# A change to a kernel

A Trainium2 kernel in raw Bass. Each change is traced through the code before it is run; then its result is given, and at the end why.

## The inputs

From the reference program:

~~~python
D_MODEL = 1024
BATCH = 1
SEQ = 256
DEPTH = 2
BRANCH_WIDTH = 512
N_BRANCHES = 3
SWA_Q_HEADS = 8
SWA_KV_HEADS = 2
SWA_GROUP = SWA_Q_HEADS // SWA_KV_HEADS
SWA_HEAD_DIM = BRANCH_WIDTH // SWA_Q_HEADS
WINDOW = 128
N_BUCKETS = 32
MAX_DISTANCE = 128
CONV_CHANNELS = BRANCH_WIDTH
CONV_WIDTH = 31
MLA_HEADS = 8
MLA_Q_RANK = 256
MLA_KV_RANK = 128
MLA_NOPE_DIM = 64
MLA_ROPE_DIM = 32
MLA_V_DIM = BRANCH_WIDTH // MLA_HEADS
ROPE_THETA = 10000.0
Q_BLOCK = 128
D_FF = 4 * D_MODEL
EPS = 1e-6
NEG_INF = -1e30
IN_SPLIT_SIZES = (
    SWA_Q_HEADS * SWA_HEAD_DIM,
    SWA_KV_HEADS * SWA_HEAD_DIM,
    SWA_KV_HEADS * SWA_HEAD_DIM,
    2 * CONV_CHANNELS,
    MLA_Q_RANK,
    MLA_KV_RANK,
    MLA_ROPE_DIM,
    N_BRANCHES * D_MODEL,
)
IN_COLS = sum(IN_SPLIT_SIZES)
IN_SPLIT_POINTS = tuple(sum(IN_SPLIT_SIZES[: i + 1]) for i in range(len(IN_SPLIT_SIZES) - 1))
GRID_W = 64
CTX_LEN = 256
RET_HEADS = 4
RET_DK = 128
RET_DV = 128
RET_CHUNK = 128
NA_HEADS = 8
def setup_inputs(seed=0):
    out = dict(first_inputs(seed))
    for name, value in second_inputs(seed + 1).items():
        if name != "x":
            out[name + "_2"] = value
    return out
def setup_inputs(seed=0):
    import zlib
    import numpy as np
    out = dict(_drawn_inputs(seed))
    spreads = {}
    factors = {'swa_sinks': 7.705,
     'g_q_norm': 8.0,
     'g_kv_norm': 4.817,
     'b_dw': 2.871,
     'b_conv_ln': 5.753,
     'ctx_2': 3.421,
     'b_mod_2': 5.042,
     'ab_log_decay_2': 28.64,
     'ab_rpb_2': 64.0,
     'pool_scale_2': 5.812,
     'moe_b_r1_2': 40.706,
     'moe_b_r2_2': 46.406}
    for name, (base, spread) in spreads.items():
        noise = np.random.default_rng([zlib.crc32(name.encode()), seed]).standard_normal(out[name].shape)
        drawn = base * np.exp(spread * noise) if base else spread * noise
        out[name] = jnp.asarray(drawn.astype(out[name].dtype))
    for name, factor in factors.items():
        out[name] = (out[name] * factor).astype(out[name].dtype)
    return out
~~~

## The kernel

This version passes the check below. Parts that the changes do not touch are left out, as marked.

~~~python
from contextlib import ExitStack
import numpy as np
import concourse.bass as bass
from concourse import mybir
F32 = mybir.dt.float32
F32R = mybir.dt.float32r
I32 = mybir.dt.int32
ALU = mybir.AluOpType
ACT = mybir.ActivationFunctionType
AX = mybir.AxisListType
P = 128
T = 256
D = 1024
KT = D // P
# ... lines 15 to 26 left out
EXPERTS, GROUPS, PER_GROUP = 32, 4, 8
RET = 4
GRID = 64
# ... lines 30 to 33 left out
MOD_CHUNKS = 12
# ... lines 35 to 61 left out
GROUP_OF = 4
TURNS = EXPERTS // GROUP_OF
SLOTS = 64
MAX_ROUNDS = T // SLOTS
# ... lines 66 to 79 left out
PARAM, N_PARAM = columns([
    ("g_final", KT), ("g_mix", 2 * KT), ("g_mlp", 2 * KT), ("g_q", 2 * 2), ("g_kv", 2),
    ("w_dw", 2 * CT * TAPS), ("b_dw", 2 * CT), ("g_conv", 2 * CT), ("b_conv", 2 * CT),
    ("cond", KT * 2), ("b_mod", 2 * 48), ("ln_g", 4 * KT), ("ln_b", 4 * KT), ("pool_scale", KT),
    ("sinks", 2 * HEADS), ("rel_bias", N_BUCKETS * HEADS), ("log_decay", 2 * RET),
# ... lines 85 to 91 stand in the diff
    ("axial_cos", T), ("axial_sin", T)])
def bucket_thresholds():
    n = np.arange(0, 4096)
    nf = np.maximum(n, 16).astype(np.float32)
    large = 16 + (np.log(nf / np.float32(16)) / np.float32(np.log(8.0)) * np.float32(16)).astype(np.int32)
    b = np.where(n < 16, n, np.minimum(large, 31))
    return [int(np.argmax(b >= k)) for k in range(1, N_BUCKETS)]
def shape_constants():
    p = np.arange(P)
    c = np.zeros((P, N_CONST), np.float32)
    def put(name, v):
        a, b = CONST[name]
        c[:, a:b] = v
    put("ident", np.eye(P))
    put("ones", 1.0)
    put("mask_cur", np.where(p[None, :] <= p[:, None], 0.0, NEG))
    put("mask_prev", np.where(p[None, :] > p[:, None], 0.0, NEG))
    put("lower", p[None, :] <= p[:, None])
# ... lines 110 to 115 stand in the diff
    put("na_mask", np.where((kc >= w0) & (kc < w0 + 16), 0.0, NEG))
    freq = np.exp(np.float32(-np.log(10000.0)) * np.arange(16, dtype=np.float32) / np.float32(16))
    put("rope_freq", freq[p % 16][:, None])
    put("rope_sign", np.where(p % 32 < 16, -1.0, 1.0)[:, None])
    token = p[:, None] + P * np.arange(2)[None, :]
    put("sum4", p[:, None] % 32 == np.arange(2 * MOD_CHUNKS)[None, :])
    put("left_f", T - 1 - token)
    put("left_b", token)
    put("rank4", np.tile(np.arange(GROUPS, 0, -1), 2)[None, :])
    put("rank8", np.tile(np.arange(PER_GROUP, 0, -1), 2)[None, :])
# ... lines 126 to 142 left out
    band = np.zeros((P, 4, 2, T), np.float32)
# ... lines 144 to 150 left out
class Signals:
# ... lines 152 to 155 left out
    def sem(self, kind):
        if kind not in self.sems:
            self.sems[kind] = self.stack.enter_context(self.nc.semaphore(kind))
        return self.sems[kind]
    def give(self, ins, kind, *key):
        assert self.owner.setdefault(kind, self.engine) == self.engine, f"{kind}: one engine raises a semaphore"
        self.count[kind] = self.count.get(kind, 0) + 1
        if key:
            self.at[(kind, *key)] = (kind, self.count[kind])
        ins.then_inc(self.sem(kind), 1)
        return self.count[kind]
    def note(self, event, kind, value):
        self.at[event] = (kind, value)
    def of(self, *event):
        if self.counted:
            return self.counted[event]
        return self.at.get(event, ("not_counted_yet", 1))
    def wait(self, eng, *event):
        kind, value = self.of(*event)
        eng.wait_ge(self.sem(kind), value)
    def value(self, *event):
        kind, value = self.of(*event)
        assert kind == event[0] or not self.counted, f"{event}: raised as {kind}"
        return value
    def base(self, kind, value=None):
# ... lines 181 to 183 left out
def two_blocks_kernel(nc, stream, experts, tokens, ctx_tokens, params, consts, consts2, pool_band, positions,
                      na_bias, out, counted):
    stack = ExitStack()
    with stack:
        def sb(name, shape, dt=F32):
            return stack.enter_context(nc.sbuf_tensor(name, shape, dt))
        S = Signals(nc, stack, counted)
# ... lines 191 to 202 left out
        stat = sb("stat", [P, 2, 512])
        small = sb("small", [P, 384])
        par = sb("par", [P, N_PARAM])
        con = sb("con", [P, N_CONST])
        pos_i = sb("pos_i", [P, T + 2], I32)
        norm_cols = sb("norm_cols", [P, 3, 4 * KT])
        banks = [stack.enter_context(nc.psum_tensor(f"bank{i}", [P, 512], F32)) for i in range(4)]
        sums = [stack.enter_context(nc.psum_tensor(f"sums{i}", [P, 512], F32)) for i in range(4)]
        def prm(name, i=0, n=1):
            a = PARAM[name][0] + i
            return par[:, a:a + n]
        def cst(name, i=0, n=None):
            a, b = CONST[name]
            return con[:, a + i:(b if n is None else a + i + n)]
# ... lines 217 to 236 left out
        PL = carve(arena, [("band", 8, T), ("rows", 4, 2 * T)])
# ... lines 238 to 249 left out
        M, MS = carve(wide, m_spec), carve(split["wide"], m_spec)
        m2_spec = [("place", 2, GROUP_OF * SLOTS), ("weighted", 2, GROUP_OF * 2 * SLOTS), ("y_low", 512)]
        M2, M2S = (carve(v.rearrange("p a b -> p (a b)"), m2_spec) for v in (scratch, split["scratch"]))
        rows_low = split["smax"][:, 2:6, :]
# ... lines 254 to 258 left out
        weight_of = smax[:, 0, 0:64].rearrange("p (t e) -> p t e", t=2)
        member = smax[:, 0, 64:128].rearrange("p (t e) -> p t e", t=2)
        rank = smax[:, 0, 128:192].rearrange("p (t e) -> p t e", t=2)
        rounds_i = sb("rounds", [P, 2], I32)
# ... lines 263 to 265 left out
        def rounds_of(eng, i):
            S.wait(eng, "rounds", i)
            return eng.value_load(rounds_i[0:1, 0:1], min_val=1, max_val=MAX_ROUNDS)
# ... lines 269 to 293 left out
        def open_bank(pe, *fill):
            b = fills["n"] % 4
            last = fills["free"][b]
            if last is not None:
                S.wait(pe, "read", *last)
            S.note(("bank", *fill), "bank", b)
            fills["free"][b] = fill
            fills["n"] += 1
            return banks[b]
        def open_side(pe, *fill):
            b = side_fills["n"] % 4
            last = side_fills["free"][b]
            if last is not None:
                S.wait(pe, "read", *last)
# ... lines 308 to 310 left out
            return sums[b]
        def filled(ins, *fill):
            S.give(ins, "filled", *fill)
        def take(eng, *fill):
            S.wait(eng, "filled", *fill)
            return bank_of(*fill)
        def read(kind, value, *fill):
            S.note(("read", *fill), kind, value)
        @block.sync
        def _(sp):
            S.engine = "sync"
            def load_chunk(n, frees=None):
# ... lines 323 to 329 stand in the diff
                    for q in range(EXPERT_CHUNKS * GROUP_OF):
                        e, t = q // EXPERT_CHUNKS, q % EXPERT_CHUNKS
                        if t == 1 and not (first and e < 2):
                            continue
                        if first and i and q == EXPERT_RING - 1:
                            S.wait(sp, "chunk_used", C_POOL)
                        if not first or e >= 2:
                            sp.wait_ge(S.sem(f"moe{i}_{FREED_BY[t]}"), it * 4 + (e - 1))
                        n = i * EXPERTS * EXPERT_CHUNKS + q
                        src = experts[bass.ds(turn_no * 12 + n, 1), :, :].rearrange("a p c -> p (a c)")
                        sp.dma_start(expert_slots[q % EXPERT_RING], src)\
                          .then_inc(S.sem(f"moe{i}_landed{q % EXPERT_RING}"), 16)
                if i == 0:
                    S.wait(sp, "chunk_used", C_POOL - 1)
# ... lines 344 to 346 left out
                S.wait(sp, "rounds", i)
# ... lines 348 to 352 left out
            sp.dma_start(con[:, :], consts).then_inc(S.sem("consts_landed"), 16)
            sp.dma_start(x[:, :, :], tokens).then_inc(S.sem("tokens_landed"), 16)
            sp.dma_start(par[:, :], params).then_inc(S.sem("params_landed"), 16)
            n = 0
            while n < N_CHUNKS:
# ... lines 358 to 360 left out
                if mlp:
                    kind, done = S.of("mlp_done_base", mlp[0])
                    with sp.Fori(0, MLP_CHUNKS // 4 - 1) as i:
                        for j in range(4):
                            sp.wait_ge(S.sem("mlp_chunk_done"), i * 4 + (done + j + 1))
# ... lines 366 to 373 left out
            for b in range(4):
                h_pair_ready(sp, 1, 1, b)
                sp.dma_start(out[:, 2 * b:2 * b + 2, :], x[:, 2 * b:2 * b + 2, :]).then_inc(S.sem("stored"), 16)
            sp.wait_ge(S.sem("stored"), 4 * 16)
        @block.gpsimd
        def _(pool):
# ... lines 380 to 389 left out
            pool.dma_start(PL["band"], pool_band.rearrange("p (a b) -> p a b", a=8)).then_inc(S.sem("band_landed"), 16)
        @block.tensor
        def _(pe):
# ... lines 393 to 398 left out
            def product(dst, terms, first=True):
                for i, (a, b) in enumerate(terms):
                    mm = pe.matmul(dst, a, b, start=(first and i == 0), stop=(i == len(terms) - 1))
                return mm
# ... lines 403 to 416 left out
            def transposed(dst, src):
                return pe.transpose(dst, src, ident)
# ... lines 419 to 496 left out
            def open_attended(l, pair):
                b = 1 + 2 * (pair % 2)
                if pair >= 2:
                    S.wait(pe, "read", "y", l, pair - 2)
# ... lines 501 to 527 left out
            def to_model(src, chunk_at, wait_for, *fill):
                for i in range(4):
# ... lines 530 to 535 left out
                    bank = open_bank(pe, *fill, i)
                    for j in range(2):
                        c = (column_pair_from + j) * P
                        mm = product(bank[:, j * T:(j + 1) * T], [(w[:, k, c:c + P], src(k)) for k in range(KT)])
                    filled(mm, *fill, i)
                    used_with(n, *S.at[("filled", *fill, i)])
            def zero_sums(*read_by):
                if read_by:
# ... lines 544 to 550 stand in the diff
                for b in range(4):
                    if fills["free"][b] is not None:
                        S.wait(pe, "read", *fills["free"][b])
            def mlp(l):
                n0 = chunk_mlp(l)
                banks_free()
                fb, rb, db = S.base("filled"), S.of("mlp_hidden_base", l)[1], S.base("mlp_chunk_done")
                S.note(("mlp_filled_base", l), "filled", fb)
                S.note(("mlp_done_base", l), "mlp_chunk_done", db)
                lb = S.of("mlp_low_base", l)[1]
                def three(dst, w_hi, w_lo, v_hi, v_lo, start, stop):
                    pe.matmul(dst, w_hi, v_hi, start=start, stop=False, skip_group_check=True)
                    pe.matmul(dst, w_hi, v_lo, start=False, stop=False, skip_group_check=True)
# ... lines 564 to 575 left out
                    mm.then_inc(S.sem("filled"), 1)
# ... lines 577 to 793 left out
            def na_weigh(u):
# ... lines 795 to 798 left out
                if u == 0:
                    for b in range(2):
                        S.wait(pe, "read", *side_fills["free"][b])
# ... lines 802 to 811 left out
            def out_half(c, half, buf):
                n = C_ABOUT + c
                hi, lo = ab_weights(n, half, buf)
                for i in range(2):
                    if c == 0:
                        bank = sums[2 + i]
                        if half == 0:
                            S.wait(pe, "read", *side_fills["free"][2 + i])
# ... lines 820 to 845 left out
            def layer_norm_sums(i, s):
                bank = open_bank(pe, "sum", "post", i, s)
                for b in range(4):
                    pe.wait_ge(S.sem("added"), S.value("added", i, s, b))
# ... lines 850 to 852 left out
                bank = open_bank(pe, "sum2", "post", i, s)
                for b in range(4):
                    pe.wait_ge(S.sem("post_squares"), S.value("post_squares", i, s, b))
                    for k in (2 * b, 2 * b + 1):
# ... lines 857 to 885 stand in the diff
                    ins.then_inc(S.sem(f"moe{i}_{kind}"), 1)
                def landed(it, q):
                    raised(f"landed{q % EXPERT_RING}", it, 16 * (q // EXPERT_RING + 1), 32)
                    return expert_slots[q % EXPERT_RING]
                def gather(buf, j, bank):
                    for a in range(2):
                        k = 2 * j + a
                        c = (k % 4) * P
                        mm = product(bank[:, a * T:(a + 1) * T],
                                     [(MS["by_token"][:, t, k * P:(k + 1) * P], place_split[buf][:, t, :]) for t in range(2)]
                                     + [(rows_low[:, 2 * t + k // 4, c:c + P], place_split[buf][:, t, :]) for t in range(2)])
                    give(mm, "gather_done")
                def gate_up(it, e, buf):
# ... lines 899 to 909 left out
                def turn(it, e, buf):
                    raised("hidden", it, e + 1, 4)
                    for j in range(2):
                        transposed(banks[1][:, j * P:(j + 1) * P], M["hidden"][:, j * P:(j + 1) * P])
                    for t in range(2):
                        mm = transposed(banks[1][:, T + t * P:T + (t + 1) * P],
                                        weighted_at[buf][:, t, 2 * e * SLOTS:2 * (e + 1) * SLOTS])
                    give(mm, "turn_done")
                def down(it, e):
                    raised("turned", it, e + 1, 4)
                    w = landed(it, 3 * e + 2).rearrange("p (k c) -> p k c", k=4)
                    for k in range(4):
                        at = (k % 2) * P + (k // 2) * 64
                        for half in range(2):
# ... lines 924 to 936 stand in the diff
                        if not last:
                            if e == 0:
                                raised("placed", it, 2, 1)
                            raised("gather_kept", it, 4 + e, 4)
                            gather(1 - buf, e, banks[3])
                        turn(it, e, buf)
                        raised("y_kept", it, e + 1, 4)
                        spread((e + 1) % 2)
                        down(it, e)
                rounds = rounds_of(pe, i)
# ... lines 947 to 963 stand in the diff
            moe(0)
            layer_norm_sums(0, 1)
            w = chunk(C_POOL)[:, 0:2048].rearrange("p (g k c) -> p g k c", g=4, k=2)
            def pool_rows(g):
                h_pair_ready(pe, 0, 1, g)
                bank = open_bank(pe, "pool_rows", g)
                for t in range(2):
                    mm = product(bank[:, t * T:(t + 1) * T],
                                 [(h[:, 2 * g + k, t * P:(t + 1) * P], w[:, g, k, :]) for k in range(2)])
                filled(mm, "pool_rows", g)
            def pool_band_of(g):
# ... lines 975 to 982 stand in the diff
            pool_rows(1)
            pool_band_of(0)
            pool_rows(2)
            pool_band_of(1)
# ... lines 987 to 991 left out
            moe(1)
            layer_norm_sums(1, 1)
        @block.scalar
        def _(act):
# ... lines 996 to 1016 left out
            def copy_mod(l):
                S.wait(act, "mod_product", l, MOD_CHUNKS - 1)
# ... lines 1019 to 1032 left out
            def turned(l, u, n):
# ... lines 1034 to 1048 left out
            def block_1(l):
# ... lines 1050 to 1109 left out
                def high(i, j, part):
                    slot = (n0 + j) % RING
                    act.wait_ge(S.sem(f"slot_landed{slot}"), i * 16 + 16 * ((n0 + j) // RING + 1))
                    if j or not isinstance(i, int) or i:
                        act.wait_ge(S.sem("filled" if part == 0 else "mlp_chunk_done"),
                                    i * 4 + ((fb if part == 0 else db) + j - 1))
                    act.activation(HI[("up", "down")[part]][:, j % 2, :], ring[:, slot, 2048 * part:2048 * part + 2048],
                                   ACT.Copy).then_inc(S.sem("mlp_high"), 1)
                def step(i, last=False):
                    for j in range(4):
# ... lines 1120 to 1122 left out
                        act.wait_ge(S.sem("filled"), i * 4 + (fb + j + 1))
                        act.wait_ge(S.sem("mlp_hidden"), i * 4 + (hb + j - 1))
                        act.activation(hid[:, j % 2, :], banks[j][:, :], ACT.Relu).then_inc(S.sem("relued"), 1)
# ... lines 1126 to 1224 left out
            for u in range(16 + 3):
# ... lines 1226 to 1231 left out
                if 2 <= u < 18:
                    turned("na", u - 2, 512)
                if u == 4:
                    ab_high(C_ABOUT + 1, 0, 0, (C_ABOUT, 0))
                if u >= 3 and (u - 3) % 4 == 3:
                    pair = (u - 3) // 4
                    S.wait(act, "filled", "y", "na", pair)
                    S.give(act.activation(Y_HIGH[:, 4 + pair, :], sums[pair % 2][:, T * (pair // 2):T * (pair // 2) + T], ACT.Copy),
# ... lines 1240 to 1254 stand in the diff
                    src = experts[bass.ds(turn_no * 12 + n, 1), :, :].rearrange("a p c -> p (a c)")
                    act.dma_start(expert_slots[q % EXPERT_RING], src)\
                       .then_inc(S.sem(f"moe{i}_landed{q % EXPERT_RING}"), 16)
                def turn(it, g, last=False):
                    for e in range(GROUP_OF):
                        act.wait_ge(S.sem(f"moe{i}_up_done"), it * 4 + (e + 1))
                        act.activation(M["silu"], banks[0][:, 0:T], ACT.Silu).then_inc(S.sem(f"moe{i}_silued"), 1)
                        if e < 2:
                            load_up(g, e + 2)
                        elif not last:
                            load_up(g + 1, e - 2)
                        act.wait_ge(S.sem(f"moe{i}_turn_done"), it * 4 + (e + 1))
                        act.activation(M["turned"][:, e % 2, 0:T], banks[1][:, 0:T], ACT.Copy)\
                           .then_inc(S.sem(f"moe{i}_turned"), 1)
                        act.activation(smax[:, 1, T:2 * T], banks[1][:, T:2 * T], ACT.Copy,
                                       accum_out=slot_weight[:, e % 2:e % 2 + 1]).then_inc(S.sem(f"moe{i}_weight_summed"), 1)
                        act.wait_ge(S.sem(f"moe{i}_down_done"), it * 4 + (e + 1))
                        act.wait_ge(S.sem(f"moe{i}_weight_summed"), it * 4 + (e + 1))
                        act.activation(MS["y"], banks[2][:, :], ACT.Copy, scale=slot_weight[:, e % 2:e % 2 + 1])\
                           .then_inc(S.sem(f"moe{i}_y_high"), 1)
                S.wait(act, "rounds", i)
# ... lines 1276 to 1286 left out
            def post_norm(i, s):
# ... lines 1288 to 1291 left out
                last = (i, s) == (1, 1)
                for b in range(3):
                    act.wait_ge(S.sem("scaled_by_root"), S.value("scaled_by_root", i, s, b))
                    for k in (2 * b, 2 * b + 1):
                        if last:
                            ins = act.activation(x[:, k, :], x[:, k, :], ACT.Identity, scale=prm("ln_g", 3 * KT + k),
                                                 bias=prm("ln_b", 3 * KT + k))
                        else:
# ... lines 1300 to 1313 stand in the diff
            post_norm(1, 0)
            moe(1)
            post_norm(1, 1)
        @block.vector
        def _(dve):
            S.engine = "vector"
            def link(ins):
                n = S.give(ins, "dve_step")
                dve.wait_ge(S.sem("dve_step"), n)
            def done(ins, *fill):
                read("dve_read", S.give(ins, "dve_read"), *fill)
# ... lines 1325 to 1353 left out
            def first_steps():
# ... lines 1355 to 1363 left out
                c1 = 6.28125
# ... lines 1365 to 1522 left out
            def block_1(l):
# ... lines 1524 to 1607 left out
                def low(i, j, part):
                    slot = (n0 + j) % RING
                    dve.wait_ge(S.sem("mlp_high"), i * 8 + (wb + 2 * j + part + 1))
# ... lines 1611 to 1857 left out
            def scale_x():
                v = flat(x[:, :, :])
                link(dve.tensor_scalar(v, v, float(ALPHA), None, ALU.mult))
            def residual(i, s, j, bank_for, kind, gate=None):
                for b in range(4):
                    bank, fill = bank_for(b)
                    for q in range(2):
                        k = 2 * b + q
                        g = gate(k) if gate else modv(i, j, k)
                        ins = dve.scalar_tensor_tensor(out=x[:, k, :], in0=bank[:, q * T:(q + 1) * T], scalar=g,
                                                       in1=x[:, k, :], op0=ALU.mult, op1=ALU.add)
                    n = S.give(ins, "added", i, s, b)
                    if fill:
                        read("added", n, *fill)
                dve.wait_ge(S.sem("added"), S.count["added"])
# ... lines 1873 to 1882 left out
            def one_hot(dst, vals, top, rank, tmp, tmp1, n):
                link(dve.tensor_reduce(top, vals, AX.X, ALU.max))
                link(dve.tensor_tensor(tmp, vals, top.unsqueeze(2).to_broadcast([P, 2, n]), ALU.is_ge))
                link(dve.tensor_tensor(tmp, tmp, rank, ALU.mult))
                link(dve.tensor_reduce(tmp1, tmp, AX.X, ALU.max))
                link(dve.tensor_tensor(dst, tmp, tmp1.unsqueeze(2).to_broadcast([P, 2, n]), ALU.is_equal))
            def route(i):
                r = smax[:, 1, 0:256]
                def piece(a, *dims):
                    v = r[:, a:a + int(np.prod(dims))]
                    return v.rearrange("p (a b) -> p a b", a=dims[0]) if len(dims) == 2 else v
                lg, tmp4, oh4 = piece(0, 2, 36), piece(72, 2, 4), piece(80, 2, 4)
                m4, c4, gate = piece(88, 2), piece(90, 2), piece(92, 2)
# ... lines 1896 to 1901 stand in the diff
                m = S.give(ins, "dve_read")
                read("dve_read", m, "router", i)
                dve.wait_ge(S.sem("dve_read"), m)
                g = lg[:, :, 0:4]
                one_hot(oh4, g, m4, cst("rank4").rearrange("p (a b) -> p a b", a=2), tmp4, c4, GROUPS)
                S.give(dve.tensor_tensor(small[:, 0:8].rearrange("p (a b) -> p a b", a=2), g,
                                         m4.unsqueeze(2).to_broadcast([P, 2, 4]), ALU.subtract), "router_shifted", i)
                for t in range(2):
                    ins = dve.tensor_tensor(prod[:, t], lg[:, t, 4:36].rearrange("p (g e) -> p g e", g=4),
                                            oh4[:, t].unsqueeze(2).to_broadcast([P, 4, 8]), ALU.mult)
                link(ins)
                link(dve.tensor_reduce(le, prod.rearrange("p t g e -> p t e g"), AX.X, ALU.add))
                rank8 = cst("rank8").rearrange("p (a b) -> p a b", a=2)
                one_hot(oh1, le, m1, rank8, tmp8, c1, PER_GROUP)
                link(dve.scalar_tensor_tensor(out=le, in0=oh1, scalar=-3e38, in1=le, op0=ALU.mult, op1=ALU.add))
                one_hot(oh2, le, m2, rank8, tmp8, c1, PER_GROUP)
                S.give(dve.tensor_tensor(small[:, 8:10], m2, m1, ALU.subtract), "top_shifted", i)
                link(dve.tensor_tensor(tmp8, oh1, oh2, ALU.add))
                by_group = "p (g e) -> p g e"
                for t in range(2):
                    ins = dve.tensor_tensor(member[:, t, :].rearrange(by_group, g=4),
                                            tmp8[:, t].unsqueeze(1).to_broadcast([P, 4, 8]),
                                            oh4[:, t].unsqueeze(2).to_broadcast([P, 4, 8]), ALU.mult)
                give_link(ins, "members", i)
                def keep_low(t, half):
                    dve.wait_ge(S.sem("rows_high"), S.value("rows_high", i, t, half))
                    bank = bank_of("rows", i, t, half)
# ... lines 1929 to 1952 stand in the diff
                fullest, more = small[:, 10:11], small[:, 12:14]
                n = S.give(dve.tensor_reduce(fullest, bank[:, 64:96], AX.X, ALU.max), "dve_read")
                read("dve_read", n, "rank", i)
                dve.wait_ge(S.sem("dve_read"), n)
                link(dve.tensor_scalar(flat2(rank), flat2(rank), -1.0, None, ALU.add))
                link(dve.tensor_scalar(small[:, 16:16 + MAX_ROUNDS], cst("full"), fullest, None, ALU.is_lt))
                link(dve.tensor_reduce(more[:, 0:1], small[:, 16:16 + MAX_ROUNDS], AX.X, ALU.add))
# ... lines 1960 to 1967 stand in the diff
                        ranks = rank[:, t, bass.ds(g * 4, 4)].unsqueeze(2).to_broadcast(four)
# ... lines 1969 to 1974 stand in the diff
                        w = weight_of[:, t, bass.ds(g * 4, 4)].unsqueeze(2).unsqueeze(3).to_broadcast(twice)
                        at = place_split[buf][:, t, :].bitcast(F32).rearrange("p (e s) -> p e s", e=GROUP_OF).unsqueeze(2)
                        ins = dve.tensor_tensor(weighted_at[buf][:, t, :].rearrange("p (e a s) -> p e a s", e=GROUP_OF, a=2),
                                                at.to_broadcast(twice), w, ALU.mult)
                def keep_gathered(it, j, buf, bank):
                    dve.wait_ge(S.sem(f"moe{i}_gather_done"), it * 4 + (j + 1))
                    dve.tensor_copy(flat2(gathered[buf][:, 2 * j:2 * j + 2, :]), bank[:, :])\
                       .then_inc(S.sem(f"moe{i}_gather_kept"), 1)
# ... lines 1983 to 1988 stand in the diff
                           .then_inc(S.sem(f"moe{i}_hidden"), 1)
                        if not last:
                            keep_gathered(it + 1, e, 1 - buf, banks[3])
                        dve.wait_ge(S.sem(f"moe{i}_weight_summed"), it * 4 + (e + 1))
                        dve.tensor_scalar(MS["turned"][:, e % 2, T:2 * T], banks[1][:, T:2 * T], 0.0, None, ALU.is_gt)\
                           .then_inc(S.sem(f"moe{i}_slots_turned"), 1)
                        dve.wait_ge(S.sem(f"moe{i}_y_high"), it * 4 + (e + 1))
# ... lines 1996 to 2008 stand in the diff
                    experts_of(rnd * TURNS + (TURNS - 2), TURNS - 2, 0)
                    experts_of(rnd * TURNS + (TURNS - 1), TURNS - 1, 1, last=True)
# ... lines 2011 to 2019 stand in the diff
                bank = take(dve, "pool_rows", g)
                read("pool_rows_kept", S.give(dve.tensor_copy(PL["rows"][:, g, :], bank[:, :]), "pool_rows_kept", g), "pool_rows", g)
            for k in range(KT):
                ins = dve.tensor_tensor(small[:, 8 + k:9 + k], prm("pool_scale", k), modv(1, 2, k), ALU.mult)
            link(ins)
            dve.wait_ge(S.sem("x_scaled"), S.value("x_scaled", 0, 1))
            def pool_bank(b):
                fill = ("pool", b)
                return take(dve, *fill), fill
            residual(1, 0, 2, pool_bank, None, gate=lambda k: small[:, 8 + k:9 + k])
            post_norm(1, 0)
            moe(1)
# ... lines 2032 to 2037 left out
def pack_weights(a):
    out = np.zeros((N_CHUNKS, P, CW), np.float32)
    def put(n, v, at=0):
        v = v.reshape(P, -1)
        out[n, :, at:at + v.shape[1]] = v
    r = np.arange
    for l in range(LAYERS):
        w = by_partition(a["w_in"][l])
        pe = 2176 + r(32)
        tiles = []
# ... lines 2048 to 2072 left out
        for half in range(2):
# ... lines 2074 to 2087 left out
    for half in range(2):
# ... lines 2089 to 2100 left out
def pack_params(a):
    out = np.zeros((P, N_PARAM), np.float32)
    def put(name, v):
        i, j = PARAM[name]
        out[:, i:j] = v
# ... lines 2106 to 2123 left out
        half, qc = p // GRID, p % GRID
# ... lines 2125 to 2127 left out
def layout(inputs):
# ... lines 2129 to 2131 left out
    c, c2, band = shape_constants()
# ... lines 2133 to 2145 left out
    ins = {}
    for name, (shape, dtype) in shapes.items():
        ins[name] = nc.dram_tensor(f"in_{name}", shape, mybir.dt.from_np(dtype), kind="ExternalInput").ap()
# ... lines 2149 to 2158 left out
        ins, out = program(nc, shapes)
# ... lines 2160 to 2163 left out
~~~

## The check

Each version is built for the chip and then run in the instruction-level simulator with its race detector on. The run must end, and the outputs must be finite and agree with the reference within bounds. A version can fail by a data race, a semaphore race, a deadlock, NaN or inf, wrong values, a read of memory that it has not written, or a refusal by the build. The simulator fills memory that was never written with NaN and refuses most reads of bytes that still belong to an earlier tile. The race detector takes semaphore waits and drains, with what follows from them, as order. Queue order serves between TensorE's matmuls and transposes, except in the row-tile case below; on another engine it does not order a compute instruction's write after an earlier compute instruction's read, whatever the distance. It also counts as data races, when nothing orders them, two engines on one PSUM bank and 32-partition quadrant, reads included; two matmuls from different row tiles of one tiling mode into one bank and quadrant; and two Pool instructions in which different Q7 cores both read or both write the same 16 partitions, the cores being counted from each operand's start partition. A wait on an engine's compute instruction covers its earlier compute instructions. Most reads of SBUF or PSUM bytes last written under another tensor's name are refused, padding included.

## Change 1, to the kernel above

~~~diff
--- before.py
+++ after.py
@@ -85,7 +85,7 @@
     ("b_router", 2 * 36), ("w_router", 2 * KT * 36)])
 CONST, N_CONST = columns([
     ("ident", P), ("ones", P), ("mask_cur", P), ("mask_prev", P), ("lower", P),
-    ("swap64", P), ("before", P), ("slot_no", SLOTS), ("full", MAX_ROUNDS), ("na_mask", GRID), ("rope_freq", 1), ("rope_sign", 1), ("sum4", 2 * MOD_CHUNKS), ("left_f", 2), ("left_b", 2),
+    ("swap64", P), ("fold64", 36), ("before", P), ("slot_no", SLOTS), ("full", MAX_ROUNDS), ("na_mask", GRID), ("rope_freq", 1), ("rope_sign", 1), ("sum4", 2 * MOD_CHUNKS), ("left_f", 2), ("left_b", 2),
     ("rank4", 2 * GROUPS), ("rank8", 2 * PER_GROUP)])
 CONST2, N_CONST2 = columns([
     ("dist_f", 384), ("dist_b", 384), ("diag", 384), ("dec_f", T), ("dec_b", T),
@@ -110,6 +110,7 @@
     put("before", p[:, None] < p[None, :])
     put("slot_no", np.arange(SLOTS)[None, :])
     put("full", SLOTS * np.arange(MAX_ROUNDS)[None, :])
+    put("fold64", p[:, None] % 64 == np.arange(36)[None, :])
     put("swap64", (p[:, None] + 64) % P == p[None, :])
     qc, kc = (p % GRID)[:, None], np.arange(GRID)[None, :]
     w0 = np.clip(qc - 8, 0, GRID - 16)
@@ -323,7 +324,7 @@
                 if n >= RING:
                     S.wait(sp, "chunk_used", slot_before(n))
                 if n == C_POOL:
-                    S.wait(sp, "moe_summed", 0)
+                    S.wait(sp, "moe_summed", 0, 1)
                 sp.dma_start(ring[:, slot_of(n), :], stream[n]).then_inc(S.sem(f"slot_landed{slot_of(n)}"), 16)
             def load_experts(i):
                 def turn(it, turn_no, first=False):
@@ -544,7 +545,7 @@
                     S.wait(pe, *read_by)
                 zero = S_zero
                 for b in range(4):
-                    mm = pe.matmul(sums[b][:, :], zero, con[:, 0:512], start=True, stop=False, skip_group_check=True)
+                    mm = pe.matmul(sums[b][:, 0:2], zero, con[:, 0:2], start=True, stop=False, skip_group_check=True)
                 return mm
             S_zero = small[:, 256:384]
             def banks_free():
@@ -857,29 +858,38 @@
                         mm = pe.matmul(bank[:, 0:T], ones, scratch[:, k, :], start=(k == 0), stop=(k == KT - 1))
                 filled(mm, "sum2", "post", i, s)
             def moe(i):
-                bank = open_bank(pe, "router", i)
                 for b in range(4):
                     h_pair_ready(pe, i, 0, b)
                     for k in (2 * b, 2 * b + 1):
-                        for t in range(2):
-                            mm = pe.matmul(bank[:, t * 64:t * 64 + 36], h[:, k, t * P:(t + 1) * P],
-                                           prm("w_router", (i * KT + k) * 36, 36), start=(k == 0 and t == 0),
-                                           stop=(k == KT - 1), skip_group_check=True)
+                        a = 64 * (k % 2)
+                        mm = pe.matmul(sums[k % 2][a:a + 36, 0:T], prm("w_router", (i * KT + k) * 36, 36), h[:, k, :],
+                                       start=(k < 2), stop=(k >= KT - 2))
+                        if k >= KT - 2:
+                            filled(mm, "router_rows", i, k % 2)
+                def rows(t, half):
+                    bank = open_bank(pe, "rows", i, t, half)
+                    for k in range(4):
+                        mm = transposed(bank[:, k * P:(k + 1) * P], h[:, 4 * half + k, t * P:(t + 1) * P])
+                    filled(mm, "rows", i, t, half)
+                rows(0, 0)
+                for part in range(2):
+                    pe.wait_ge(S.sem(f"router_kept{part}"), S.value(f"router_kept{part}", i))
+                S.note(("bank", "router", i), "bank", 7)
+                bank = sums[3]
+                for t in range(2):
+                    mm = product(bank[:, t * 64:t * 64 + 36], [(stat[0:100, 0, T + t * P:T + (t + 1) * P], cst("fold64")[0:100])])
                 filled(mm, "router", i)
-                for t in range(2):
-                    for half in range(2):
-                        bank = open_bank(pe, "rows", i, t, half)
-                        for k in range(4):
-                            mm = transposed(bank[:, k * P:(k + 1) * P], h[:, 4 * half + k, t * P:(t + 1) * P])
-                        filled(mm, "rows", i, t, half)
-                zero_sums("added", 0, i, 3)
+                rows(1, 0)
+                rows(0, 1)
+                rows(1, 1)
                 S.wait(pe, "members", i)
-                bank = open_bank(pe, "rank", i)
+                S.note(("bank", "rank", i), "bank", 6)
+                bank = sums[2]
                 product(bank[:, 0:32], [(cst("before"), member[:, 0, :])])
                 product(bank[:, 32:64], [(ones, member[:, 0, :]), (cst("before"), member[:, 1, :])])
                 filled(product(bank[:, 64:96], [(ones, member[:, 0, :]), (ones, member[:, 1, :])]), "rank", i)
-                pe.wait_ge(S.sem("rows_low"), S.value("rows_low", i, 1, 1))
-                banks_free()
+                zero_sums("read", "rank", i)
+                first_banks = [S.of("bank", "rows", i, t, half)[1] for half in range(2) for t in range(2)]
                 def raised(kind, it, add, per_turn):
                     pe.wait_ge(S.sem(f"moe{i}_{kind}"), it * per_turn + add)
                 def give(ins, kind):
@@ -924,13 +934,16 @@
                             mm = pe.matmul(banks[2][64 * half:64 * half + 64, :], M["turned"][:, e % 2, at:at + 64],
                                            w[:, k, 512 * half:512 * half + 512], start=(k == 0), stop=(k == 3))
                     give(mm, "down_done")
-                def spread(before):
+                def spread(before, last=False):
                     for m in range(4):
                         for part in (MS["y"], M2S["y_low"]):
                             for n in (m, m + 4):
                                 a, c = 64 * (n // 4), m * P
-                                pe.matmul(sums[n // 2][:, (n % 2) * T:(n % 2 + 1) * T], part[a:a + 64, c:c + P],
-                                          MS["turned"][a:a + 64, before, T:2 * T], start=False, stop=False, skip_group_check=True)
+                                mm = pe.matmul(sums[n // 2][:, (n % 2) * T:(n % 2 + 1) * T], part[a:a + 64, c:c + P],
+                                               MS["turned"][a:a + 64, before, T:2 * T], start=False,
+                                               stop=(last and part is M2S["y_low"]), skip_group_check=True)
+                        if last and m % 2 == 1:
+                            S.give(mm, "moe_summed", i, m // 2)
                 def experts_of(it, buf, last=False):
                     for e in range(GROUP_OF):
                         gate_up(it, e, buf)
@@ -947,17 +960,16 @@
                 with pe.Fori(0, rounds) as rnd:
                     raised("placed", rnd, 1, TURNS)
                     for j in range(4):
-                        gather(0, j, banks[3 - j])
+                        if j % 2 == 0:
+                            pe.wait_ge(S.sem("rows_low"), S.value("rows_low", i, 1, j // 2))
+                        gather(0, j, banks[first_banks[j]])
                     with pe.Fori(0, TURNS // 2 - 1) as g:
                         for b in range(2):
                             experts_of(rnd * TURNS + g * 2 + b, b)
                     experts_of(rnd * TURNS + (TURNS - 2), 0)
                     experts_of(rnd * TURNS + (TURNS - 1), 1, last=True)
                 pe.wait_ge(S.sem(f"moe{i}_y_kept"), rounds * EXPERTS + 1)
-                spread(1)
-                for b in range(4):
-                    mm = pe.matmul(sums[b][:, :], S_zero, con[:, 0:512], start=False, stop=True, skip_group_check=True)
-                S.give(mm, "moe_summed", i)
+                spread(1, last=True)
                 fills["n"] = 0
                 fills["free"] = [None] * 4
             layer_norm_sums(0, 0)
@@ -975,8 +987,9 @@
                 pe.wait_ge(S.sem("pool_rows_kept"), S.value("pool_rows_kept", g))
                 bank = open_bank(pe, "pool", g)
                 for j in range(2):
-                    mm = product(bank[:, j * T:(j + 1) * T],
-                                 [(PL["rows"][:, g, t * T + j * P:t * T + (j + 1) * P], PL["band"][:, 2 * g + t, :]) for t in range(2)])
+                    for t, (c0, c1) in enumerate(((0, P + 8), (P - 8, T))):
+                        mm = pe.matmul(bank[:, j * T + c0:j * T + c1], PL["rows"][:, g, t * T + j * P:t * T + (j + 1) * P],
+                                       PL["band"][:, 2 * g + t, c0:c1], start=(j == 0 and t == 0), stop=True, skip_group_check=True)
                 filled(mm, "pool", g)
             pe.wait_ge(S.sem("band_landed"), 16)
             pool_rows(0)
@@ -1240,15 +1253,23 @@
                            "y_high", pair)
             ab_high(C_ABOUT + 1, 1, 0, (C_ABOUT + 1, 0))
             def moe(i):
-                for t in range(2):
-                    for half in range(2):
-                        bank = take(act, "rows", i, t, half)
-                        S.give(act.activation(MS["by_token"][:, t, 512 * half:512 * half + 512], bank[:, :], ACT.Copy),
-                               "rows_high", i, t, half)
+                def rows_high(t, half):
+                    bank = take(act, "rows", i, t, half)
+                    S.give(act.activation(MS["by_token"][:, t, 512 * half:512 * half + 512], bank[:, :], ACT.Copy),
+                           "rows_high", i, t, half)
+                S.wait(act, "filled", "router_rows", i, 1)
+                S.give(act.activation(stat[64:100, 0, T:2 * T], sums[1][64:100, 0:T], ACT.Copy), "router_kept1", i)
+                scale_x(i, 0, range(0, 2))
+                rows_high(0, 0)
+                scale_x(i, 0, range(2, 4))
+                rows_high(1, 0)
+                rows_high(0, 1)
+                rows_high(1, 1)
                 S.wait(act, "router_shifted", i)
                 S.give(act.activation(small[:, 0:8], small[:, 0:8], ACT.Exp), "router_exps", i)
                 S.wait(act, "top_shifted", i)
                 S.give(act.activation(small[:, 8:10], small[:, 8:10], ACT.Exp), "top_exps", i)
+                scale_x(i, 0, range(4, KT))
                 def load_up(turn_no, e):
                     q = EXPERT_CHUNKS * e + 1
                     n = i * EXPERTS * EXPERT_CHUNKS + q
@@ -1300,14 +1321,16 @@
                             ins = act.activation(h[:, k, :], x[:, k, :], ACT.Identity, scale=norm_col(i, s, "h_gain", k),
                                                  bias=norm_col(i, s, "h_shift", k))
                     S.give(ins, "h_act", i, s, b)
-                if last:
-                    return
-                for k in range(KT):
+                if s and not last:
+                    scale_x(i, s, range(KT))
+            def scale_x(i, s, tiles):
+                for k in tiles:
                     if k == 6:
                         act.wait_ge(S.sem("h_dve"), S.value("h_dve", i, s))
                     ins = act.activation(x[:, k, :], x[:, k, :], ACT.Identity, scale=norm_col(i, s, "x_gain", k),
                                          bias=norm_col(i, s, "x_shift", k))
-                S.give(ins, "x_scaled", i, s)
+                    if k == KT - 1:
+                        S.give(ins, "x_scaled", i, s)
             post_norm(0, 0)
             moe(0)
             post_norm(0, 1)
@@ -1896,6 +1919,12 @@
                 le, tmp8, oh1, oh2 = piece(96, 2, 8), piece(112, 2, 8), piece(128, 2, 8), piece(144, 2, 8)
                 m1, m2, c1, w1, w2 = piece(160, 2), piece(162, 2), piece(164, 2), piece(166, 2), piece(168, 2)
                 prod = r[:, 192:256].rearrange("p (t g e) -> p t g e", t=2, g=4)
+                dve.memset(stat[32:64, 0, T:2 * T], 0.0)
+                S.wait(dve, "filled", "router_rows", i, 0)
+                S.give(dve.tensor_copy(stat[0:36, 0, T:2 * T], sums[0][0:36, 0:T]), "router_kept0", i)
+                dve.tensor_scalar(MS["turned"][:, 1, T:2 * T], con[:, 0:T], 0.0, None, ALU.mult)
+                dve.tensor_scalar(M2S["y_low"], con[:, 0:512], 0.0, None, ALU.mult)
+                dve.tensor_scalar(MS["y"], con[:, 0:512], 0.0, None, ALU.mult).then_inc(S.sem(f"moe{i}_y_kept"), 1)
                 bank = take(dve, "router", i)
                 for t in range(2):
                     ins = dve.tensor_tensor(lg[:, t, :], bank[:, t * 64:t * 64 + 36], prm("b_router", 36 * i, 36), ALU.add)
@@ -1929,24 +1958,24 @@
                     low = dve.tensor_tensor(rows_low[:, 2 * t + half, :], bank[:, :],
                                             MS["by_token"][:, t, 512 * half:512 * half + 512].bitcast(F32), ALU.subtract)
                     read("rows_low", S.give(low, "rows_low", i, t, half), "rows", i, t, half)
+                def weights():
+                    S.wait(dve, "router_exps", i)
+                    link(dve.tensor_reduce(gate, small[:, 0:8].rearrange("p (a b) -> p a b", a=2), AX.X, ALU.add))
+                    S.wait(dve, "top_exps", i)
+                    link(dve.tensor_scalar(w1, small[:, 8:10], 1.0, None, ALU.add))
+                    link(dve.tensor_tensor(w1, w1, gate, ALU.mult))
+                    link(dve.reciprocal(w1, w1))
+                    link(dve.tensor_tensor(w2, w1, small[:, 8:10], ALU.mult))
+                    link(dve.tensor_tensor(oh1, oh1, w1.unsqueeze(2).to_broadcast([P, 2, 8]), ALU.mult))
+                    link(dve.tensor_tensor(oh2, oh2, w2.unsqueeze(2).to_broadcast([P, 2, 8]), ALU.mult))
+                    link(dve.tensor_tensor(oh1, oh1, oh2, ALU.add))
+                    for t in range(2):
+                        ins = dve.tensor_tensor(weight_of[:, t, :].rearrange(by_group, g=4),
+                                                oh1[:, t].unsqueeze(1).to_broadcast([P, 4, 8]),
+                                                oh4[:, t].unsqueeze(2).to_broadcast([P, 4, 8]), ALU.mult)
+                    link(ins)
                 keep_low(0, 0)
-                S.wait(dve, "router_exps", i)
-                link(dve.tensor_reduce(gate, small[:, 0:8].rearrange("p (a b) -> p a b", a=2), AX.X, ALU.add))
-                S.wait(dve, "top_exps", i)
-                link(dve.tensor_scalar(w1, small[:, 8:10], 1.0, None, ALU.add))
-                link(dve.tensor_tensor(w1, w1, gate, ALU.mult))
-                link(dve.reciprocal(w1, w1))
-                link(dve.tensor_tensor(w2, w1, small[:, 8:10], ALU.mult))
-                link(dve.tensor_tensor(oh1, oh1, w1.unsqueeze(2).to_broadcast([P, 2, 8]), ALU.mult))
-                link(dve.tensor_tensor(oh2, oh2, w2.unsqueeze(2).to_broadcast([P, 2, 8]), ALU.mult))
-                link(dve.tensor_tensor(oh1, oh1, oh2, ALU.add))
-                for t in range(2):
-                    ins = dve.tensor_tensor(weight_of[:, t, :].rearrange(by_group, g=4),
-                                            oh1[:, t].unsqueeze(1).to_broadcast([P, 4, 8]),
-                                            oh4[:, t].unsqueeze(2).to_broadcast([P, 4, 8]), ALU.mult)
-                link(ins)
-                for t, half in ((0, 1), (1, 0), (1, 1)):
-                    keep_low(t, half)
+                keep_low(1, 0)
                 bank = take(dve, "rank", i)
                 dve.scalar_tensor_tensor(out=flat2(rank), in0=bank[:, 0:64], scalar=1.0, in1=flat2(member),
                                          op0=ALU.add, op1=ALU.mult)
@@ -1960,8 +1989,9 @@
                 link(dve.tensor_scalar(more[:, 0:1], more[:, 0:1], 1.0, None, ALU.max))
                 link(dve.tensor_scalar(more[:, 1:2], more[:, 0:1], -1.0, None, ALU.add))
                 give_link(dve.tensor_copy(rounds_i[:, :], more), "rounds", i)
+                return keep_low, weights
             def moe(i):
-                route(i)
+                keep_low, weights = route(i)
                 def place(it, g, buf):
                     four = [P, GROUP_OF, SLOTS]
                     for t in range(2):
@@ -1969,6 +1999,7 @@
                         ins = dve.tensor_tensor(place_split[buf][:, t, :].rearrange("p (e s) -> p e s", e=GROUP_OF),
                                                 cst("slot_no").unsqueeze(1).to_broadcast(four), ranks, ALU.is_equal)
                     ins.then_inc(S.sem(f"moe{i}_placed"), 1)
+                def weigh_places(it, g, buf):
                     dve.wait_ge(S.sem(f"moe{i}_placed"), it + 1)
                     twice = [P, GROUP_OF, 2, SLOTS]
                     for t in range(2):
@@ -1983,6 +2014,7 @@
                 def experts_of(it, g, buf, last=False):
                     if not last:
                         place(it + 1, g + 1, 1 - buf)
+                        weigh_places(it + 1, g + 1, 1 - buf)
                     for e in range(GROUP_OF):
                         dve.wait_ge(S.sem(f"moe{i}_silued"), it * 4 + (e + 1))
                         dve.tensor_tensor(M["hidden"], banks[0][:, T:2 * T], M["silu"], ALU.mult)\
@@ -1996,13 +2028,16 @@
                         dve.scalar_tensor_tensor(out=M2S["y_low"], in0=banks[2][:, :], scalar=slot_weight[:, e % 2:e % 2 + 1],
                                                  in1=MS["y"].bitcast(F32), op0=ALU.mult, op1=ALU.subtract)\
                            .then_inc(S.sem(f"moe{i}_y_kept"), 1)
-                dve.tensor_scalar(MS["turned"][:, 1, T:2 * T], con[:, 0:T], 0.0, None, ALU.mult)
-                dve.tensor_scalar(M2S["y_low"], con[:, 0:512], 0.0, None, ALU.mult)
-                dve.tensor_scalar(MS["y"], con[:, 0:512], 0.0, None, ALU.mult).then_inc(S.sem(f"moe{i}_y_kept"), 1)
-                with dve.Fori(0, rounds_of(dve, i)) as rnd:
-                    place(rnd * TURNS, 0, 0)
+                rounds = rounds_of(dve, i)
+                first_banks = [S.of("bank", "rows", i, t, half)[1] for half in range(2) for t in range(2)]
+                place(0, 0, 0)
+                keep_low(0, 1)
+                keep_low(1, 1)
+                weights()
+                with dve.Fori(0, rounds) as rnd:
                     for j in range(4):
-                        keep_gathered(rnd * TURNS, j, 0, banks[3 - j])
+                        keep_gathered(rnd * TURNS, j, 0, banks[first_banks[j]])
+                    weigh_places(rnd * TURNS, 0, 0)
                     with dve.Fori(0, TURNS // 2 - 1) as g:
                         for b in range(2):
                             experts_of(rnd * TURNS + g * 2 + b, g * 2 + b, b)
@@ -2011,9 +2046,12 @@
                     dve.tensor_scalar(flat2(rank), flat2(rank), -float(SLOTS), None, ALU.add)\
                        .then_inc(S.sem(f"moe{i}_ranks_left"), 1)
                     dve.wait_ge(S.sem(f"moe{i}_ranks_left"), rnd + 1)
-                S.wait(dve, "moe_summed", i)
+                    place(rnd * TURNS + TURNS, 0, 0)
                 dve.wait_ge(S.sem("x_scaled"), S.value("x_scaled", i, 0))
-                residual(i, 1, 5, lambda b: (sums[b], None), None)
+                def moe_bank(b):
+                    S.wait(dve, "moe_summed", i, b % 2)
+                    return sums[b], None
+                residual(i, 1, 5, moe_bank, None)
                 post_norm(i, 1)
             moe(0)
             for g in range(4):
~~~

### Trace

1. Hunks in order.
   - `fold64` (36 columns) joins `con` after `swap64`; its values are p % 64 == column.
   - Sync waits on `moe_summed, 0, 1`.
   - `zero_sums` writes columns 0:2 of each sums bank.
   - PE router: weights stationary, even k to sums[0][0:36], odd k to sums[1][64:100], folded into sums[3]; rank moves to sums[2]; the rows order changes; `banks_free` goes.
   - `spread` closes itself with two `moe_summed` signals.
   - Round gathers use `first_banks`.
   - Pool band products are narrowed.
   - ACT: `router_kept1`, rows order, `scale_x` in pieces.
   - DVE: `stat` memset and copy, zero fills moved early, `weights` deferred, `place` split from `weigh_places` and moved, residual waits per bank.

2. Constants. `con[:, 0:512]` is still ident, ones and the two masks, since `fold64` comes later. All are finite, so times 0.0 gives zero. `fold64[0:100]` has ones at p=c and p=64+c for c below 36. Rows 36 to 63 have p % 64 of at least 36, hence no one.

3. Router matmuls. k=0 and k=1 have start=True; k=0,2,4,6 sum in sums[0] quadrants 0 and 1, k=1,3,5,7 in sums[1] quadrants 2 and 3. `stop=(k >= KT - 2)` closes k=6 and k=7, each followed by `filled`. Output is 36 by 256 fp32, 1024 bytes, inside a bank, and start partition 64 is a legal column tile. Are the sums banks free? For i=0, `h_pair_ready` is after layer norm sums, which wait on all four `added`. For i=1, residual(1,0) is issued by DVE after residual(0,1), whose reads of sums are then covered by `added` 1,0. The removed wait on `added, 0, i, 3` is implied.

4. Is all of `stat[0:100, 0, T:2T]` written before the fold reads it? DVE memsets 32:64, copies 0:36; ACT copies 64:100. PE waits on `router_kept0` and `router_kept1`; the first covers the memset. Each signal has one owner. Partitions 36 to 63 hold zero, so 0 times 0. Memset and copy overlap on partitions 32 to 35, both DVE writes. No read lies between them, and DVE is strict FIFO by the Trainium skill's SBUF/PSUM account of queues; the check's stated same-engine exception concerns a write after a read. That leaves some risk. Against earlier DVE reads of `stat` in post_norm: those lines are left out; DVE's own h tiles 6 and 7 need x after `scaled_by_root`, which calls for a wait covering such reads.

5. Bank numbers: `S.note(("bank", "router", i), "bank", 7)` with `sums[3]`, and 6 with `sums[2]`. The body of `bank_of` is left out; 4+b for a side bank fits both numbers. DVE reads router from sums[3] while PE writes rows to banks 0 to 3 and, after `members`, rank to sums[2]. No shared bank.

6. `zero_sums("read", "rank", i)`: the rank read is a later `dve_read` than the router read, so it covers sums[3] and sums[2]; the kept signals cover sums[0] and sums[1]. By the Trainium skill's PSUM page a first matmul clears the bits of the whole 2 KiB bank over the written quadrants, here all 128 partitions, whatever columns it writes. Columns 0:2 become zero with the bit set, 2:512 are clear. Does the stale router data there leak? The first spread (e=0, `before`=1) visits n=0 to 7, covering both halves of each bank at all 128 partitions: its `MS["y"]` matmul overwrites clear columns with 0·0, then `y_low` accumulates. It does not leak.

7. Zero fills: `turned[:,1]`, `y_low`, `y` now follow the wait on router_rows 0. PE reached k=6 after waiting for h pairs 0 to 3, so the squares in scratch and the attention data in wide are consumed. The one increment of `y_kept` is on the last fill and covers the others. ACT's first `y_high` write comes after `down_done`, after PE's `y_kept` wait.

8. Row banks. PE issues rows (t,half) = (0,0),(1,0),(0,1),(1,1) and takes four consecutive banks. `for half in range(2) for t in range(2)` lists the same order, hence four distinct banks. `gather(j=0)` waits on `rows_low` (1,0), which follows (0,0); each low follows its `rows_high`. It needs half 0 only, as k//4 = j//2 = 0. j=2 waits on (1,1). Both reads of each target bank are done.

9. Could gate_up write banks[0] before a gather there is kept? The wait in gate_up is left out. In the old order gather 3 used banks[0] and had to be kept first; gather_kept 4 covers all four under any permutation. In a second round, e.g. for i=1, gather 0 enters bank 0 at once. PE waits placed ≥ 9; that `place` follows DVE's last reads and its waits on silued, weight_summed and y_high, which cover ACT's reads. Closed for banks 0 to 3.

10. Placed count: one before the loop, seven in a round's experts_of, one at the end. Round 0 starts at 1, round 1 at 9 = 8·1+1; turn it needs it+2, met by the place of it+1. In turn 7 `last` skips it. The final surplus place writes place_split[0], whose PE readers were waited on through gather_done and whose DVE reader precedes the `ranks_left` wait. It also reads updated ranks after that wait. The next writer of `place_split[0]` follows `added`, which covers it.

11. `weigh_places` moved after keep_gathered: PE's `turn` reads weighted_at after `hidden`, which DVE gives later than the weighing. `weights()` is linked and precedes it. Its inputs oh1, oh2 and oh4 in `smax[:, 1, 0:256]` are left alone by rank, place and keep_low; ACT writes only T:2T.

12. Cycle test. ACT waits router_rows 1, then rows, then `router_shifted`. DVE gets router after kept1, gives shifted and members, keeps (0,0),(1,0), takes rank, gives rounds, keeps the rest, then needs the exps. ACT gives those after its four rows. PE's rank needs only `members`. No ring.

13. `scale_x`: ACT writes x[0..1] after waiting on router_rows 1, which followed PE's waits for all h pairs. k=6 still waits `h_dve`. `x_scaled` is given at k=7, once for each (0,0), (0,1), (1,0). Tiles 0–1, 2–3, 4–7 cover eight once.

14. Summed signals: after m=1, n=0,1,4,5 are final, i.e. sums[0] and sums[2]; after m=3, sums[1] and sums[3]. `b % 2` maps b=0,2 to the first and 1,3 to the second. PE then writes only sums[1] and sums[3] while DVE reads sums[0]; DVE reaches sums[1] after the second. Row tiles at 0 and 64 never share a bank. Stop flags sit on the last `y_low` matmul of every column.

15. Pool: j=0,t=0 clears the bank and writes 0:136; t=1 writes 120:256, adding on 120:136, overwriting the rest. j=1 finds clear bits at 256 on, the same way. Values are right if the band reaches at most 8 tokens from the source; the band lines are left out, so this is open.

16. No printed line gives a certain fault. The riskiest new access is PE's read of `stat[0:100]`, closed by the two `router_kept` waits over memset and copies. Residual doubts are the overlapping DVE writes in `stat`, the unseen `bank_of`, and the pool radius. The forecast is a pass.

Verdict before the run: it passes the check (chance of passing: 77 in 100).

### Result

The version failed with a data race.

~~~text
RaceCondition: Single-core race (core 0)
WRITE(stat) without proper synchronization with prior op WRITE(stat) which is DVE instruction #1533, but this WRITE is only synchronized with DVE instructions through #1532.
Prior Instruction I-11557 : DVE Memset out=[dt.float32@stat_set+33024:[[1024, 32], [1, 256]]] mode=Const constant=0 
Current Instruction I-11559 : DVE TensorCopy wait:S[filled]>=296 out=[dt.float32@stat_set+256:[[1024, 36], [1, 256]]] in=[dt.float32@sums0_set:[[512, 36], [1, 256]]]  update:S[router_kept0]++1
~~~

## Trying a fix

Step 4 names this overlap: Memset #1533 writes `stat` partitions 32 to 63, and the TensorCopy after it writes 0 to 35, synchronised only through #1532. The memset must have completed before the copy starts; starting it at 36 would leave the 32-partition boundary, so `link` supplies the wait.

~~~diff
--- before.py
+++ after.py
@@ -1920,5 +1920,5 @@
                 m1, m2, c1, w1, w2 = piece(160, 2), piece(162, 2), piece(164, 2), piece(166, 2), piece(168, 2)
                 prod = r[:, 192:256].rearrange("p (t g e) -> p t g e", t=2, g=4)
-                dve.memset(stat[32:64, 0, T:2 * T], 0.0)
+                link(dve.memset(stat[32:64, 0, T:2 * T], 0.0))
                 S.wait(dve, "filled", "router_rows", i, 0)
                 S.give(dve.tensor_copy(stat[0:36, 0, T:2 * T], sums[0][0:36, 0:T]), "router_kept0", i)
~~~

`link` raises `dve_step` on the memset and waits for it, so the copy is ordered behind it, and `router_kept0` still covers both writes for PE. Another raise on a counter that DVE owns already shifts no fixed count, needs no space and cannot close a cycle. The three zero fills write separate tensors. What remains is faults that this early stop hid: the moved `place`, the new bank order and the pool radius. Chance of passing: 79 in 100.

The patched version passed the check.

The pass confirms that `link` supplies the missing order between memset and copy; the patched version was not run on a chip. It removes the reported race and keeps every part of the change. The forecast says "The three zero fills write separate tensors", but `MS["turned"]` and `MS["y"]` are both carved from `split["wide"]`. No other printed place needs the same mend.

## Why change 1 failed

The deciding rule is the check's, and the message bears it out: on DVE, order comes from semaphore waits and drains, and queue order did not serve for this write after write. The change added both writes, so no earlier wait stood between them.

On a chip, the Trainium skill's VectorE page has a model under which an instruction whose output starts in another quadrant than the last output into that memory is held until all earlier Vector instructions finish. The memset starts in quadrant 1 and the copy in quadrant 0, so the copy would be held. By that model only the checker objects; the page says that no vendor document describes it, and no chip run is shown.

The trace in hindsight. Step 4 went wrong. It found the overlap, then leaned on "DVE is strict FIFO" and left "some risk". Strict FIFO speaks of the queue, not of completion. The check counts semaphore waits and drains as order and grants queue order to TensorE. That it spells out a write after a read for other engines did not exempt a write after a write.

The printed code showed the gap: the memset has neither `link` nor `S.give`, and `S.wait(dve, "filled", "router_rows", i, 0)` waits on TensorE work that waits for nothing from the memset.

Step 16 carried the error on. It said that no printed line gives a certain fault and forecast a pass, though the printed memset and copy race under this check. Its remark that the two `router_kept` waits close TensorE's read of `stat[0:100]` holds, but those waits order the writers before that read, not the memset before the copy. The recounted figures of steps 6, 8 and 10 hold. The doubts on `bank_of` and the pool radius were not the fault reported, and the patched version passed with both lines of code as they were.

To carry over. When two instructions of one engine other than TensorE write the same bytes, look for a drain between them or for a wait before the second that follows from the first. The semaphore may be raised by the first write, by a later compute instruction of its engine, or by another engine's work that itself waited for the first write. A wait on work that does not depend on the first write does not order them under this check.
